# Forgetting attention and multi-head latent attention block with gated output projection

A Trainium2 kernel in Tile, and a series of changes to it. Each change is traced through the code, then its result is given.

The kernel normalises `x`, projects it through `w_in`, runs forget-gated heads and latent-attention heads, gates both and projects them through `w_out` with a residual. Float32 operands are split into high and low F32R parts for the matmuls, and most of the large products are done as seven block products (`p1`, `p2`, `g5`, `g3`, `g7`, `q6`, `p4`) whose partial results are combined from PSUM by the Vector and Scalar engines. Weights stream through `wp` (`raw`, `whi`, `wlo`, three slots each), with some raw tiles in `sp` and `vr`, and most large activations share the 28 slots of pool `sp`. Small steps wait in the deque `todo` and are emitted between the matmuls of a product, or all at once by `drain()`. Tile derives the semaphores from the accesses, so data order, PSUM reuse and slot reuse all follow from the order in which the code emits its instructions.

## The inputs

The reference program's inputs, by name, type and shape:

~~~text
x: float32 [1, 512, 2048]
positions: int32 [1, 512]
g_pre: float32 [1, 2048]
w_in: float32 [1, 2048, 6472]
g_q_latent: float32 [1, 768]
w_uq: float32 [1, 768, 1536]
g_kv_latent: float32 [1, 512]
w_ukv: float32 [1, 512, 2048]
b_forget: float32 [1, 8]
w_out: float32 [1, 2048, 2048]
g_post: float32 [1, 2048]
~~~

## The kernel

This version passes the check below. Parts that the changes do not touch are left out, as marked.

~~~python
import math
from collections import deque
from contextlib import ExitStack
import numpy as np
import concourse.bass as bass
import concourse.tile as tile
from concourse import mybir
from concourse._compat import with_exitstack
from concourse.masks import make_causal_mask, make_identity
F32 = mybir.dt.float32
F32R = mybir.dt.float32r
I32 = mybir.dt.int32
AF = mybir.ActivationFunctionType
ALU = mybir.AluOpType
AX = mybir.AxisListType
P = 128
D = 2048
S = 512
NT = S // P
NK = D // P
HW = 128
NH = 8
NOPE, ROPE, DV = 128, 64, 128
QK = NOPE + ROPE
QR, KVR = 768, 512
EPS = 1e-6
THETA = 10000.0
NEG = -3.0e38
O_KV = QR
O_KR = O_KV + KVR
O_GM = O_KR + ROPE
O_FQ = O_GM + NH * DV
O_FK = O_FQ + NH * HW
O_FV = O_FK + NH * HW
O_F = O_FV + NH * HW
O_GF = O_F + NH
SC_M = QK**-0.5
SC_F = HW**-0.5
RND = 12582912.0
L4 = KVR // 2
KL = L4 + ROPE
HALF = S // 2
NSLOT = 28
# ... lines 44 to 51 left out
TURN = split_const(2 * math.pi, 8, 5)
BIG_TURN = split_const(2 * math.pi * 4096, 6, 6)
# ... lines 54 to 70 left out
):
    nc = tc.nc
    pe, act, dve, pool = nc.tensor, nc.scalar, nc.vector, nc.gpsimd
    cst = ctx.enter_context(tc.tile_pool(name="cst", bufs=1))
    sp = ctx.enter_context(tc.tile_pool(name="sp", bufs=NSLOT))
    wp = ctx.enter_context(tc.tile_pool(name="wp", bufs=3))
    inner = ctx.enter_context(ExitStack())
    tb = inner.enter_context(tc.tile_pool(name="tb", bufs=1))
    tp = inner.enter_context(tc.tile_pool(name="tp", bufs=4))
    heads_room = ctx.enter_context(ExitStack())
    v_room = ctx.enter_context(ExitStack())
    vr = v_room.enter_context(tc.tile_pool(name="vr", bufs=5))
    dr = ctx.enter_context(tc.tile_pool(name="dr", bufs=1, space=bass.MemoryType.DRAM))
    ps = ctx.enter_context(tc.tile_pool(name="ps", bufs=4, space=bass.MemoryType.PSUM))
    def slot(name, dt=F32, shape=(P, 2, S)):
        return sp.tile(list(shape), dt, tag="s", name=name)
    def bank(tag, name, bufs):
        return ps.tile([P, 512], F32, tag=tag, name=name, bufs=bufs)
    def proj_bank(name):
        return bank("pj", name, 4)
    def att_bank(name):
        return bank("at", name, 3)
    def tmp(name, n=S):
        return tp.tile([P, n], F32, tag="t", name=name)
# ... lines 95 to 99 left out
    def whole_block(wholes, i, src, scale=None):
# ... lines 101 to 105 left out
        return to
    def in_order(*instructions):
        for i in instructions:
            tc.keep_in_program_order(i)
    def split_into(hi, lo, src, scale=None, pin=False):
# ... lines 111 to 118 left out
        if pin:
            in_order(a, b)
    def mm3(o, ah, al, bh, bl, first, last, **kw):
        pe.matmul(o, ah, bh, start=first, stop=False, **kw)
# ... lines 123 to 129 left out
    warm = cst.tile([P, P], F32, name="warm")
    dve.memset(warm, 0.0)
    wb = att_bank("warm")
    def idle(n):
        for i in range(n):
            pe.matmul(wb[:, :P], warm, warm, start=True, stop=True)
    idle(6)
    gains = cst.tile([NK, P], F32, name="gains")
    xk = [None] * NK
    xsq = []
    def load_x_part(c):
        both = slot(f"xa{c}", shape=(P, NT, 256))
        nc.sync.dma_start(both, x[0, :, c * 256 : (c + 1) * 256].rearrange("(t p) c -> p t c", p=P))
        for k in range(2):
            xk[2 * c + k] = [both[:, t, k * P : (k + 1) * P] for t in range(NT)]
        xsq.append([both[:, t, :] for t in range(NT)])
    first_x = slot("xa0", shape=(P, 2, NT, P))
    def load_x_tile(k):
        nc.sync.dma_start(first_x[:, k], x[0, :, k * P : (k + 1) * P].rearrange("(t p) c -> p t c", p=P))
        xk[k] = [first_x[:, k, t, :] for t in range(NT)]
    xsq.append([first_x[:, :, t, :] for t in range(NT)])
    act.dma_start(gains, g_pre.rearrange("o (k p) -> (o k) p", p=P))
    ident = cst.tile([P, P], F32, name="ident")
    make_identity(nc, ident)
    rows_mask = cst.tile([P, S], F32, name="mask")
    pool.memset(rows_mask[:, : S - P], 0.0)
    mask = rows_mask[:, S - P :]
    make_causal_mask(nc, mask, mask_val=NEG)
    ones_r = cst.tile([P, P], F32R, name="ones")
    ones = ones_r.bitcast(F32)
    pool.memset(ones, 1.0)
    small = cst.tile([P, 2], F32, name="small")
    half, dummy = small[:, 0:1], small[:, 1:2]
# ... lines 163 to 172 left out
    more = []
    needs, follow = {}, {}
    def raw_tile(i):
        if i in up_chunks:
            return slot(f"raw{i}", shape=(P, 1024))
        pool = more[0] if more and (i - more[1]) % 6 < 3 else wp
        return pool.tile([P, 1024], F32, tag="raw", name=f"raw{i}", bufs=3)
    def fill(i, raw):
        raws[i] = raw
        to = raw.rearrange("p (k c) -> p k c", k=2)
        first, second = chunks[i][0]
        if first is not None:
            in_order(nc.sync.dma_start(to, first))
        if second is not None:
            pool.dma_start(to, second, accum_op=ALU.add)
    def load(i, small=None):
        w, cols, k, n, width = chunks[i]
        assert state["step"] >= needs.get(i, -3) + 2
        if cols == "chain":
            return
        if cols is None:
            raw = raw_tile(i)
            for a, b in alike(raw, w):
                nc.sync.dma_start(a, b)
            raws[i] = raw
            if k is not None:
                second = slot(f"second{i}")
                nc.sync.dma_start(second, k)
                raws[i] = raw, second.rearrange("p k c -> p (k c)")
            return
        if i < 2:
            raw = slot(f"raw{i}", shape=(P, 1024))
        else:
            raw = raw_tile(i)
        v = raw[:, : n * width].rearrange("p (k c) -> p k c", k=n)
        for at, off, cnt in cols:
            (nc.sync if cnt >= P or small is None else small).dma_start(
                v[:, :, at : at + cnt],
                w[0, k * P : (k + n) * P, off : off + cnt].rearrange("(k p) c -> p k c", p=P),
            )
        raws[i] = raw
# ... lines 214 to 218 left out
    def divide(i):
# ... lines 220 to 223 left out
        hi = wp.tile([P, 1024], F32R, tag="whi", name=f"whi{i}")
        lo = wp.tile([P, 1024], F32R, tag="wlo", name=f"wlo{i}")
# ... lines 226 to 228 left out
        if i in follow:
            fill(follow[i], raw)
    state = {"loaded": 0, "divided": 0, "tiles": 0, "step": -1, "pace": 4}
    def prepare(i):
# ... lines 233 to 246 left out
    def alike(to, w):
        if len(w.shape) == 4:
            to = to.rearrange("p (k h x) -> p k h x", k=2, h=4)
            return [(to[:, k], w[:, k]) for k in range(2)]
        return [(to if len(w.shape) == 2 else to.rearrange("p (k c) -> p k c", k=2), w)]
    def add_step(n, mark):
        if n > 0:
            to, _, second = bg[n - 1]
            for a, b in alike(to, second):
                pool.dma_start(a, b, accum_op=ALU.add)
        if 0 <= n < len(bg):
            to, first, _ = bg[n]
            for a, b in alike(to, first):
                nc.sync.dma_start(a, b)
        if n + 1 < len(bg):
            nc.sync.dma_start(bg[n + 1][0][0:1, 0:16], mark)
    def sum_blocks(g, block, late, width=512, nj=4):
        n = 2 * width
        for name in ("t7", "t6", "t4", "t5"):
            W[name, g] = [dr.tile([P, n + 16], F32, name=f"{name}{g}{j}")[:, :n] for j in range(nj)]
        for j in range(nj):
            b11, b12, b21, b22 = (block(j, h, c) for h in range(2) for c in range(2))
            t7, t6 = (W[n, g][j].rearrange("p (k c) -> p k c", k=2) for n in ("t7", "t6"))
            for name, first, second in (("t7", b12, b22), ("t5", b11, b12), ("t6", b11, t7), ("t4", b21, t6)):
                if name in late:
                    W[name, g][j] = (W["t6", g][j], b21) if name == "t4" else (first, second)
                else:
                    made[name, g, j] = len(bg)
                    bg.append((W[name, g][j], first, second))
    prods = {}
    def add_products(names, plain):
        blocks = {"p1": (0, 0), "p2": (1, 0), "g3": (1, 1)}
        sums = {"p4": "t4", "q6": "t6", "g5": "t5", "g7": "t7"}
        for name, g in names:
            first = len(chunks)
            if name in blocks:
                plain(g, *blocks[name])
            else:
                for j, w in enumerate(W[sums[name], g]):
# ... lines 286 to 291 left out
                    chunks.append((w, None, second, 2, 512))
            prods[name, g] = range(first, len(chunks))
    AT = {"v": O_FV, "g": O_GF, "l": 0, "m": O_GM}
    def in_block(g, j, h, c):
# ... lines 296 to 298 left out
    def up_block(h, c):
        rows = w_ukv[0, 2 * P * h : 2 * P * (h + 1), :]
        return rows.rearrange("(k p) (h x) -> p k h x", p=P, x=NOPE + DV)[:, :, 4 * c : 4 * c + 4, NOPE:]
    sum_blocks("u", lambda j, h, c: up_block(h, c), (), nj=1)
    SEVEN = [(n, "u") for n in ("p1", "p2", "p4", "q6", "g7", "g5", "g3")]
    def plain_up(g, h, c):
        chunks.append((up_block(h, c), None, None, 2, 512))
    def plain_in(g, h, c):
        add_chunks(w_in, [(0, AT[g] + 512 * c, 512)], 8, 2, 512, 8 * h)
# ... lines 308 to 310 left out
    def add_chain(gs, name, first, second):
        for g in gs:
            prods[name, g] = range(len(chunks), len(chunks) + 4)
            for j in range(4):
                i = len(chunks)
# ... lines 316 to 319 left out
    def add_plain(gs, name, h, c):
        for g in gs:
            prods[name, g] = range(len(chunks), len(chunks) + 4)
            for j in range(4):
                chunks.append((in_block(g, j, h, c), None, None, 2, 512))
    B11, B12, B21, B22 = ((h, c) for h in range(2) for c in range(2))
    REST = ("g3", B22, None), ("g7", None, B12), ("q6", None, B11), ("p4", None, B21)
    def add_fox(p, n):
        at = {"q": O_FQ, "k": O_FK}[n] + 256 * (3 - p)
        fox[p][n] = add_chunks(w_in, [(0, at, 256)], NK, 4, 256)
# ... lines 330 to 377 left out
    def out_rows(pair):
        return (2 * pair + NH) % (2 * NH) * P
    def out_cols(c):
        n = 512 * (2 * (c % 2) + c // 2)
        return slice(n, n + 512)
    def out_block(pair, cols):
        o = out_rows(pair)
        return w_out[0, o : o + 2 * P, cols].rearrange("(k p) c -> p k c", p=P)
# ... lines 386 to 392 left out
    def add_out(g, h, c):
        for pair in (K1, K2)[h]:
            add_chunks(w_out, [(0, out_cols(2 * g + c).start, 512)], 2, 2, 512, out_rows(pair) // P)
# ... lines 396 to 402 left out
    gcol = cst.tile([P, NK + 10], F32, name="gcol")
# ... lines 404 to 423 left out
    ssq = cst.tile([P, NT, 8], F32, name="ssq")
# ... lines 425 to 437 left out
    rcol = cst.tile([P, NT], F32, name="rcol")
    rrow = tb.tile([P, S], F32, name="rrow")
    def make_rcol():
        v = cst.tile([P, NT], F32, name="v_pre")
        dve.tensor_reduce(out=v, in_=ssq, op=ALU.add, axis=AX.X)
        dve.tensor_scalar(out=v, in0=v, scalar1=1.0 / D, scalar2=EPS, op0=ALU.mult, op1=ALU.add)
        t = cst.tile([P, NT], F32, name="t_pre")
# ... lines 445 to 447 left out
    def diagonals(y, name):
        yh, yl = (cst.tile([P, NT], F32R, name=f"{name}{s}") for s in "hl")
        split_into(yh, yl, y)
        dh, dl = (tp.tile([P, S], F32R, tag="t", name=f"{name}d{s}") for s in "hl")
# ... lines 452 to 458 left out
    def make_row(out, name, dh, dl):
        pb = att_bank(name)
        pe.matmul(pb, ones_r, dh, start=True, stop=False)
        pe.matmul(pb, ones_r, dl, start=False, stop=True)
        dve.tensor_copy(out, pb)
# ... lines 464 to 468 left out
    def wait(n):
        todo.extend([lambda: None] * n)
    def drain():
        while todo:
            todo.popleft()()
    def set_pace(n):
        state.update(pace=n, tiles=0)
    def paced(w):
# ... lines 477 to 535 left out
    def cols(a, n=P):
        return lambda w, j: w[:, j, a : a + n]
    two = [cols(0), cols(P)]
    class Head:
# ... lines 540 to 545 left out
        def scores(self, b):
# ... lines 547 to 558 left out
            st = pp.tile([P, 3], F32, tag="st", name=f"st{self.name}{b}", bufs=4)
            p = pp.tile([P, n], F32, tag=f"p{b}", name=f"p{self.name}{b}")
            to, src, row = p, s[:, :n], rows_mask[:, S - n :]
            if self.fox is not None:
                row = self.fox[b]
                if len(row.shape) == 3:
                    to, src = (a.rearrange("p (b c) -> p b c", c=P) for a in (to, src))
            dve.tensor_tensor_reduce(
# ... lines 567 to 577 left out
        def flip(self, kb):
# ... lines 579 to 582 left out
            if kb == NT - 1:
                p3 = pp.tile([P, P], F32, tag="p3t", name=f"pd{self.name}")
# ... lines 585 to 587 left out
            hi = pp.tile([P, S], F32R, tag="ph", name=f"ph{self.name}{kb}", bufs=3)
            lo = pp.tile([P, S], F32R, tag="pl", name=f"pl{self.name}{kb}", bufs=3)
# ... lines 590 to 617 left out
    def gate_of(o, g, name):
        t = tmp(f"gh{name}")
        dve.scalar_tensor_tensor(out=t, in0=o, scalar=0.5, in1=rrow, op0=ALU.mult, op1=ALU.mult)
        act.activation(g, t, AF.Tanh)
        dve.scalar_tensor_tensor(out=g, in0=g, scalar=1.0, in1=t, op0=ALU.add, op1=ALU.mult)
        return g
    bcol = cst.tile([P, 1], F32, name="bcol")
    pool.memset(bcol, 0.0)
    nc.sync.dma_start(bcol[ROPE : ROPE + NH, :], b_forget.rearrange("o h -> h o"))
    rf = tb.tile([P, S], F32, name="rf")
    pool.memset(rf, 0.0)
    c_dram = dr.tile([NH, S], F32, name="c_dram")
    R = slice(ROPE, ROPE + NH)
# ... lines 631 to 635 left out
            for a, b in ((c[0].start, L4), (c[0].start + ROPE, KL)):
                m = ROPE if b < KL else NH
                dve.tensor_scalar(
                    out=r[:, a : a + m], in0=o[t][:, b : b + m], scalar1=rcol[:, t : t + 1], scalar2=None,
                    op0=ALU.mult,
                )
        return r
    def forget_sums(r):
        zu, wl, dz = (slot(f"f{i}") for i in "zwd")
        z, u, w, ln, d, zrow = (a[R, i, :] for a in (zu, wl, dz) for i in range(2))
        n = ROPE + NH
        def rows():
            pt = att_bank("rf")
            for t in range(NT):
                pe.transpose(pt[:n, t * P : (t + 1) * P], r[:, t * n : (t + 1) * n], ident)
            dve.tensor_copy(rf[:n, :], pt[:n, :])
        def number(to, src, a, op, b=None, op2=None):
            return lambda: dve.tensor_scalar(
                out=to, in0=src, scalar1=a, scalar2=b, op0=op, **({"op1": op2} if op2 else {})
            )
        def two(to, x, y, op):
            return lambda: dve.tensor_tensor(out=to, in0=x, in1=y, op=op)
        def both(to, x, a, y, op0, op1):
            return lambda: dve.scalar_tensor_tensor(out=to, in0=x, scalar=a, in1=y, op0=op0, op1=op1)
        def logs():
            act.activation(ln, w, AF.Ln)
            act.activation(dummy, warm[:, 0:1], AF.Exp)
        def scan():
            pool.memset(zrow, 0.0)
            dve.tensor_tensor_scan(rf[R, :], z, zrow, 0.0, op0=ALU.add, op1=ALU.add)
            nc.sync.dma_start(c_dram, rf[R, :])
        return [
            rows,
            number(z, rf[R, :], bcol[R, :], ALU.add),
            both(u, z, -1.0, z, ALU.mult, ALU.min),
            lambda: act.activation(u, u, AF.Exp),
            number(w, u, 1.0, ALU.add),
            logs,
            number(w, w, -1.0, ALU.add),
            number(d, w, 1e-30, ALU.max),
            lambda: dve.reciprocal(d, d),
# ... lines 677 to 685 left out
    def load_keys(h, wholes):
        both = slot(f"nk{h}")
        nc.sync.dma_start(both[:, 0, :], c_dram[h : h + 1, :].to_broadcast([P, S]))
        nc.sync.dma_start(both[:, 1, :HALF], c_dram[h : h + 1, :HALF].to_broadcast([P, HALF]))
        return both, wholes[:, 1, h % 2 * P : (h % 2 + 1) * P]
    def forget_keys(both, first):
        full, less = (both[:, i, :].rearrange("p (b c) -> p b c", b=NT) for i in range(2))
        for to, src in ((first, 0), (less[:, 3, :], 1), (less[:, 2, :], 2), (full[:, 3, :], 3)):
            in_order(dve.tensor_tensor(out=to, in0=full[:, src, :], in1=mask, op=ALU.add))
        return first, less[:, 0::3, :], both[:, 1, : 3 * P], both[:, 0, :]
    cosT = tb.tile([P, S], F32, name="cosT")
    sinT = tb.tile([P, S], F32, name="sinT")
    def rotary_tables():
        ifc = cst.tile([P, 2], F32, name="ifc")
        nc.sync.dma_start(ifc, inv_freq)
        rows = cst.tile([P, 3, P], F32, name="angles")
        r, n1, n2 = (rows[:, i, :] for i in range(3))
        for b in range(NT):
            nc.sync.dma_start(
                r[32 * b : 32 * (b + 1), :].bitcast(I32),
                positions[:, b * P : (b + 1) * P].to_broadcast([32, P]),
            )
        steps = []
        def angles():
            dve.tensor_copy(n1, r.bitcast(I32))
            dve.tensor_scalar(out=r, in0=n1, scalar1=ifc[:, 0:1], scalar2=None, op0=ALU.mult)
        steps.append(angles)
        def turns(n, c):
            def step():
                dve.tensor_scalar(out=n, in0=r, scalar1=1.0 / c, scalar2=RND, op0=ALU.mult, op1=ALU.add)
                dve.tensor_scalar(out=n, in0=n, scalar1=-RND, scalar2=None, op0=ALU.add)
            steps.append(step)
        def take(n, parts):
            for c in parts:
                steps.append(
                    lambda c=c: dve.scalar_tensor_tensor(
                        out=r, in0=n, scalar=-c, in1=r, op0=ALU.mult, op1=ALU.add
                    )
                )
        turns(n1, 2 * math.pi * 4096)
        take(n1, BIG_TURN[:4])
        turns(n2, 2 * math.pi)
        take(n2, TURN[:3])
        take(n1, BIG_TURN[4:])
        take(n2, TURN[3:])
        turns(n1, 2 * math.pi)
        take(n1, TURN[:4])
        to = dr.tile([P, 3 * P], F32, name="tables")
        def sines():
            lim = 3.1415925
            dve.tensor_scalar(out=r, in0=r, scalar1=lim, scalar2=-lim, op0=ALU.min, op1=ALU.max)
            act.activation(n2, r, AF.Sin, scale=-1.0)
            dve.scalar_tensor_tensor(out=n1, in0=r, scalar=-1.0, in1=r, op0=ALU.mult, op1=ALU.max)
            act.activation(r, r, AF.Sin)
            act.activation(n1, n1, AF.Sin, scale=-1.0, bias=half)
            pool.dma_start(to, rows.rearrange("p n c -> p (n c)"))
        def spread():
            for g in range(4):
                for table, n in ((sinT, 2 * (g % 2)), (cosT, 1)):
                    nc.sync.dma_start(
                        table[32 * g : 32 * (g + 1), :].rearrange("f (b c) -> f b c", b=NT),
                        to[:, n * P : (n + 1) * P].rearrange("(b f) c -> f b c", b=NT),
                    )
        return [*steps, sines, spread]
# ... lines 750 to 762 left out
    def operand_steps(of, j, pair, names, raw_of, place):
# ... lines 764 to 779 left out
        for n in names:
            if n == "sums":
                steps += [
                    lambda: make("g5", "a21", "a22"),
                    lambda: make("q6", "a11", "g5"),
                    lambda: part("g5"),
                    lambda: part("q6"),
                    lambda: make("g3", "a12", "q6"),
                    lambda: part("g3"),
                    lambda: make("g7", "a21", "a11"),
                    lambda: part("g7"),
# ... lines 791 to 794 left out
    def part_slot(name):
        return slot(name, F32R)
    def head_steps(j, names, raw_of, place):
        return operand_steps("o", j, (o_of[K1[j]], o_of[K2[j]]), names, raw_of, place)
    away = {}
    def away_steps(of, j, pair, plain=(), keep=None):
# ... lines 801 to 803 left out
        def put(names, src):
            to = dr.tile([P, S * len(names)], F32, name=f"away{of}{names[0]}{j}")
            pool.dma_start(to.rearrange("p (h c) -> p h c", c=HALF), src)
            for i, n in enumerate(names):
                away[n, of, j] = to[:, i * S : (i + 1) * S]
# ... lines 809 to 832 left out
    def fetch(n, of, j):
        if beside:
            both = beside[0].tile([P, 2, S], F32R, tag="c", name=f"b{of}{n}{j}", bufs=8)
# ... lines 836 to 839 left out
    def part_fetched(n, of, j):
        both = oper[n, of][j]
        split_into(both[:, 0], both[:, 1], both[:, 1].bitcast(F32), pin=True)
    def divisions(n, of):
        return [lambda j=j: part_fetched(n, of, j) for j in range(2 if of == "o" else 4)]
    def along(a, b):
        return [lambda x=x, y=y: (x(), y()) for x, y in zip(a, b)]
    def fetches(n, of):
        return [lambda j=j: fetch(n, of, j) for j in range(2 if of == "o" else 4)]
    def operand(n, of):
        def parts(kk, t):
            return [oper[n, of][kk // 2][:, x, kk % 2, t * P : (t + 1) * P] for x in range(2)]
        return parts
    def product(name, g, parts, o, first, last, rate=1, at=None, held=0, side=(), turned=False):
        side = deque(side)
        kk = 0
        def step(j, kk, t, hi, lo):
# ... lines 857 to 862 left out
            for f in range(2):
# ... lines 864 to 867 left out
                )
        rng = list(prods[name, g])
        for i in rng[: len(rng) - held]:
            hi, lo = chunk(i)
# ... lines 872 to 889 left out
    def x_steps(j):
        pair = []
        def whole(h, i):
            if not pair:
                pair.extend(slot(f"xr{n}{j}") for n in range(2))
            k = 2 * j + 8 * h + i
            dve.tensor_tensor(out=pair[h][:, i, :], in0=hh[k].bitcast(F32), in1=hl[k].bitcast(F32), op=ALU.add)
            if h and i:
                todo.extendleft(reversed(away_steps("m", j, pair, keep="g5")))
        return [lambda h=h, i=i: whole(h, i) for h in range(2) for i in range(2)]
    o_of = []
# ... lines 901 to 915 left out
    def fox_k(p, wholes):
        kb = [proj_bank(f"fk{p}{i}") for i in range(2)]
        proj_T(fox[p]["k"], [(kb[i], P, two[i]) for i in range(2)], hh, hl)
        k = []
        for i in range(2):
            t = tmp(f"fkt{p}{i}")
            dve.tensor_tensor(out=t, in0=kb[i], in1=rrow, op=ALU.mult)
            k.append(split(t, f"fk{p}{i}"))
            whole_block(wholes, 2 + i, t)
        return k
    v_tiles = {}
    def v_pair(name):
        if name not in v_tiles:
            v_tiles[name] = [
                tuple(
                    pp.tile([P, 256], F32R, tag="v" + s, name=f"{name}{s}{t}", bufs=6) for s in "hl"
                )
                for t in range(NT - 1)
            ] + [pp.tile([P, 256], F32, tag="v3", name=f"{name}3", bufs=2)]
        return v_tiles[name]
    def values_into(tiles, parts, scale=None):
# ... lines 937 to 941 left out
        else:
            in_order(act.mul(tiles[NT - 1], parts[NT - 1], scale[NT - 1]))
    def values_of(name):
        tiles = v_tiles.pop(name)
# ... lines 946 to 949 left out
    def rotary_key():
        a, b = rotate(rf, ROPE, 1.0, "k")
        dve.tensor_tensor(out=a[:ROPE, :], in0=a[:ROPE, :], in1=b[:ROPE, :], op=ALU.add)
        k = a[:ROPE, :]
        both = slot("kr", F32R)
        krh, krl = (both[:, i, :] for i in range(2))
        keys_turned.extend((krh, krl))
        act.copy(krh[:ROPE, :], k)
        act.copy(krw[:ROPE, :], k[:, :P])
        hi = krh[:ROPE, :].bitcast(F32)
        for half in range(2):
            dve.tensor_tensor(
                out=krl[half * ROPE : (half + 1) * ROPE, :], in0=k, in1=hi, op=ALU.subtract
            )
        dve.tensor_copy(krh[ROPE:, :], hi)
        dve.tensor_copy(krw[ROPE:, :], k[:, :P])
# ... lines 966 to 971 left out
    def x_wide(half, tokens):
        ts = slice(tokens * P, tokens * P + HALF)
        return lambda kk: (hh[8 * half + kk][:, ts], hl[8 * half + kk][:, ts])
    def sums_wide(n):
        return lambda kk: [oper[n, "m"][kk // 2][:, x, kk % 2, :] for x in range(2)]
    def v_slot(pair):
        return slot(f"fv{pair}", shape=(P, NT, 256))
    def load_v(pair, both):
        in_order(nc.sync.dma_start(both, v_away[pair].rearrange("p (t c) -> p t c", t=NT)))
        return both
    def split_v(pair, both):
# ... lines 983 to 987 left out
    def gate_step(h):
        g = gate_slots[h // 2][:, h % 2, :]
        gate_of(g, g, f"f{h}")
    v_away = [dr.tile([P, NT * 256], F32, name=f"v_away{i}") for i in range(4)]
    def v_block(name):
        return vr.tile([P, 2, S], F32, tag="c", name=name, bufs=4)
    def v_out(c, tokens, half):
        for i in range(2):
            to = v_away[2 * half + i].rearrange("p (t c) -> p t c", t=NT)[:, 2 * tokens : 2 * tokens + 2, :]
            pool.dma_start(to, c[:, :, 256 * i : 256 * (i + 1)])
    def two_of(make, name):
        return [make(f"{name}{i}") for i in range(2)]
# ... lines 1000 to 1002 left out
    make_rcol()
    rft = forget_parts(vb)
    l4 = slot("l4", shape=(P, NT, L4))
    for t in range(NT):
        act.copy(l4[:, t, :], vb[t][:, :L4])
    l4_away = dr.tile([P, NT * L4], F32, name="l4_away")
    pool.dma_start(l4_away, l4.rearrange("p t c -> p (t c)"))
    dg = diagonals(rcol, "rrow")
    fs = forget_sums(rft)
    wait(2)
    todo.append(lambda: make_row(rrow, "rrow", *dg))
    set_pace(1000)
    todo.append(fs[0])
    todo.extend([*x_steps(0), *x_steps(1)])
    places = [(g, j) for g in "vg" for j in range(4)]
    for g, j in places[:5]:
        fill(prods["p1", g][j], vr.tile([P, 1024], F32, tag="raw", name=f"raw{g}{j}", bufs=5))
    q0 = fox_q(0, [att_bank("fq00"), bank("pv", "fq01", 1)], v_block)
    for g, j in places[5:]:
        fill(prods["p1", g][j], wp.tile([P, 1024], F32, tag="raw", name=f"raw{g}{j}", bufs=3))
    drain()
    todo.extend([*x_steps(2), *x_steps(3)])
    f3, f5, f6, f7 = (fetches(n, "m") for n in ("g3", "g5", "q6", "g7"))
    d3, d5, d6, d7 = (divisions(n, "m") for n in ("g3", "g5", "q6", "g7"))
    to = {}
    def fold(a):
        return a.rearrange("p (f c) -> p f c", f=2)
    def place(g, c, half):
        if g == "v":
            b = to[c, half] = v_block(f"vc{c}{half}")
            to[g, c, half] = [b[:, t, :] for t in range(2)]
            return
        if (g, c) not in to:
            to[g, c] = [slot(f"{g}c{2 * c + t}") for t in range(2)]
            if g == "l":
                raws_of[1 + 2 * c : 3 + 2 * c] = to[g, c]
        to[g, c, half] = [b[:, :, half * HALF : (half + 1) * HALF] for b in to[g, c]]
    def put(g, c, half, o, op, base=None):
        for t in range(2):
            out = to[g, c, half][t]
            add = to[g, *base][t] if base else out
            src = o[t] if g == "v" else fold(o[t])
            if op == "copy":
                act.copy(out, src)
            elif op == "less":
                dve.tensor_tensor(out=out, in0=add, in1=src, op=ALU.subtract)
            else:
                dve.tensor_tensor(out=out, in0=src, in1=add, op=op)
    def one(name, g, o, first=True, rate=1, side=()):
        wide = g != "v"
        if name[0] == "p":
            at = {"p1": (0, 0), "p2": (1, 0), "p4": (1, 2)}[name]
            parts = (x_wide if wide else x_block)(*at)
        else:
            parts = sums_wide(name) if wide else operand(name, "m")
        product(name, g, parts, o, first, True, rate, turned=wide, side=side)
    def banks(n, g, last):
        return [att_bank(f"{g}{n}0"), bank("pv", f"{g}{n}1", 1)] if last else two_of(att_bank, f"{g}{n}")
    P1 = 0, 1
    def products(gs, between, out=lambda g, c, half: None):
        G, C, B = {}, {}, {}
        for name in ("g5", "g3", "g7", "q6", "p4"):
            for g in gs:
                bank_of = G if name in ("g5", "g3") else B if name == "p4" else C
                if name in ("g5", "p4"):
                    bank_of[g] = banks(name, g, g == gs[1])
                elif name == "g7":
                    C[g] = two_of(proj_bank, f"{g}c")
                rate, side = between.get((name, g), (1, ()))
                one(name, g, bank_of[g], name in ("g5", "g7", "p4"), rate, side)
                if name == "g5":
                    place(g, 1, 1)
                    put(g, 1, 1, G[g], ALU.subtract, P1)
                elif name == "g3":
                    place(g, 1, 0)
                    put(g, 1, 0, G[g], ALU.subtract, P1)
                elif name == "g7":
                    put(g, 1, 0, C[g], "less")
                elif name == "q6":
                    put(g, 1, 0, C[g], ALU.add)
                    out(g, 1, 0)
                    put(g, 1, 1, C[g], ALU.add)
                    out(g, 1, 1)
                    put(g, 0, 1, C[g], "less")
                else:
                    put(g, 0, 1, B[g], ALU.add)
                    out(g, 0, 1)
                between.get((name, g, "after"), lambda: None)()
    def out_of(g, c, half):
        if g == "v":
            v_out(to.pop((c, half)), half, c)
    A = {g: two_of(proj_bank, f"{g}a") for g in "vg"}
    for g in "vg":
        one("p1", g, A[g])
        place(g, *P1)
        put(g, *P1, A[g], "copy")
    drain()
    for g in "vg":
        one("p2", g, A[g], False, side=f3 if g == "g" else ())
        place(g, 0, 0)
        put(g, 0, 0, A[g], "copy")
        out_of(g, 0, 0)
    products(
        "vg",
        {
            ("g5", "v"): (1, d3), ("g5", "g"): (1, f7), ("g3", "g", "after"): lambda: todo.extend([*fs[1:], *rotary_tables()]),
            ("g3", "v"): (1, d7), ("g3", "g"): (1, f6), ("g7", "v"): (1, d6),
        },
        out_of,
    )
    drain()
    gate_slots += [*to["g", 0], *to["g", 1]]
    to.clear()
    q, wholes = fox_q_parts(0, q0)
    v_room.close()
    keys = [load_keys(6 + i, wholes) for i in range(2)]
    pp = heads_room.enter_context(tc.tile_pool(name="pp", bufs=2, reuse_waits="tile"))
    set_pace(6)
    wait(4)
    todo.extend(lambda h=h: gate_step(h) for h in (6, 7))
    k = fox_k(0, wholes)
    drain()
    wait(2)
    heads = None
    for p in range(4):
        if p:
            todo.extend(lambda h=h: gate_step(h) for h in (6 - 2 * p, 7 - 2 * p))
            q, wholes = fox_q_parts(p, fox_q(p, two_of(proj_bank, f"fq{p}"), slot))
            drain()
            keys = [load_keys(2 * (3 - p) + i, wholes) for i in range(2)]
# ... lines 1133 to 1142 left out
        if p == 2:
            nc.sync.dma_start(gains[0:6, :], g_q.rearrange("o (k p) -> (o k) p", p=P))
            nc.sync.dma_start(gains[6:10, :], g_kv.rearrange("o (k p) -> (o k) p", p=P))
            make_gcol(gains, NK, 10)
        vs = values_of(f"fv{3 - p}")
# ... lines 1148 to 1159 left out
        if p == 0:
            todo.insert(12, lambda vt=vt: load_v(3, vt))
            todo.append(later)
    o_of.extend(gate_slots)
    LAT = (("q", (4, 5, 0, 1, 2, 3), QR), ("k", (8, 9, 6, 7), KVR))
    raws_of = [None] * 5
    rcol2 = cst.tile([P, NT], F32, name="rcol2")
    dve.tensor_tensor(out=rcol2, in0=rcol, in1=rcol, op=ALU.mult)
    def raw(i):
        return raws_of[(i // 2 + 1) % 5][:, i % 2, :]
# ... lines 1170 to 1179 left out
    qcol, nqcol = (cst.tile([P, NT], F32, name=n) for n in ("qcol", "nqcol"))
    def latent_stats(j):
        for s in stats_steps(j):
            s()
    def stats_steps(j):
        name, _, width = LAT[j]
        acc = accs[:, j, :]
        v, y, w = (cst.tile([P, NT], F32, name=f"lat{name}_{s}") for s in "vyw")
# ... lines 1188 to 1198 left out
        def root():
            act.sqrt(w, v)
# ... lines 1201 to 1212 left out
    def latent_row(j):
        make_row(accs[:, j, :], f"lr{LAT[j][0]}", *lat_diag[j])
    latents = {}
    def latent_part(i):
# ... lines 1217 to 1220 left out
        dve.scalar_tensor_tensor(
            out=raw(i), in0=raw(i), scalar=gcol[:, NK + i : NK + i + 1], in1=accs[:, j, :],
            op0=ALU.mult, op1=ALU.mult,
        )
        latents[i] = split(raw(i), f"ln{i}")
    set_pace(1000)
    A = {g: two_of(proj_bank, f"{g}a") for g in "lm"}
    for g in "lm":
        one("p1", g, A[g])
        place(g, *P1)
        put(g, *P1, A[g], "copy")
    drain()
    for i in (*prods["g5", "l"], prods["g5", "m"][0]):
        fill(i, slot(f"rawl{i}", shape=(P, 1024)))
    l4 = slot("l4b", shape=(P, NT, L4))
    nc.sync.dma_start(l4, l4_away.rearrange("p (t c) -> p t c", t=NT))
    rotary_key()
    enqueue_values(heads)
    one("p2", "l", A["l"], False, 2)
    drain()
    place("l", 0, 0)
    put("l", 0, 0, A["l"], "copy")
    heads_room.close()
    room = ctx.enter_context(ExitStack())
    beside.append(room.enter_context(tc.tile_pool(name="rw", bufs=8, reuse_waits="tile")))
    for f in f5:
        f()
    raws_of[0] = slot("lat4")
    accs = slot("ls")
    lb = [att_bank(f"l4{i}") for i in range(2)]
    for i in range(2):
        for t in range(NT):
            pe.transpose(lb[i][:, t * P : (t + 1) * P], l4[:, t, i * P : (i + 1) * P], ident)
        latent(8 + i, lb[i])
    one("p2", "m", A["m"], False, side=[lambda: None, *d5[:2], lambda: (d5[2](), d5[3]())])
    place("m", 0, 0)
    put("m", 0, 0, A["m"], "copy")
    for j in (1, 0):
        todo.append(
            lambda j=j: todo.extendleft(
# ... lines 1261 to 1264 left out
    def later_latents():
        todo.extend(lambda i=i: latent(i, raw(i)) for i in range(4, 8))
        todo.extend([*s1, lambda: latent_part(4), lambda: latent_part(5)])
    def first_latents():
        todo.extend(lambda i=i: latent_part(i) for i in range(4))
        todo.append(lambda: latent_row(1))
        todo.extend(lambda i=i: latent_part(i) for i in range(6, 10))
    products(
        "lm",
        {
            ("g5", "l"): (1, f3), ("g5", "m"): (1, d3), ("g3", "l"): (1, f7), ("g3", "m"): (1, d7),
            ("g7", "l"): (1, f6), ("g7", "m"): (1, d6), ("q6", "m", "after"): later_latents,
            ("p4", "l", "after"): first_latents, ("p4", "m"): (2, ()),
        },
    )
    drain()
    gm = [*to["m", 0], *to["m", 1]]
    o_of.extend(gm)
    beside.clear()
    room.close()
    todo.extend(lambda i=i: latent(i, raw(i)) for i in range(4))
    todo.append(lambda: latent_stats(0))
    def gate_later(h):
        g = gm[h // 2][:, h % 2, :]
        todo.append(lambda: gate_of(g, g, f"m{h}"))
    set_pace(3.3)
    pp = heads_room.enter_context(tc.tile_pool(name="pp", bufs=2, reuse_waits="tile"))
    qnh, qnl = zip(*(latents[i] for i in LAT[0][1]))
    knh, knl = zip(*(latents[i] for i in range(6, 10)))
    def sub(to, x, y, op=ALU.subtract):
        for t in range(2):
            dve.tensor_tensor(out=to[:, t, :], in0=x[t], in1=y[t], op=op)
    def halves(a):
        return [a[:, t, :] for t in range(2)]
    todo.extend(operand_steps("u", 0, (raws_of[4], raws_of[0]), ("sums",), tmp, part_slot))
    def latent_x(half, tokens):
        def parts(kk, t):
            ts = slice((tokens + t) * P, (tokens + t + 1) * P)
            return knh[2 * half + kk][:, ts], knl[2 * half + kk][:, ts]
        return parts
    def up_product(name, parts, o, first):
        (i,) = prods[name, "u"]
        hi, lo = chunk(i, ahead_load=6)
        for j in range(2):
            for t in range(2):
                mm3(o[t], *parts(j, t), hi[:, j, :], lo[:, j, :], first and j == 0, j == 1, skip_group_check=True)
            pump(2)
            paced(hi)
    def mla_q(p):
        qb = [proj_bank(f"mq{p}{i}") for i in range(3)]
        proj_T(mla[p]["q"], [(qb[i], P, cols(i * P)) for i in range(3)], qnh, qnl, 2, 6)
        q = [[split(qb[i], f"mq{p}{i}", first=P)] for i in range(2)]
        wholes = slot(f"mw{p}")
        qw = [[whole_block(wholes, i, qb[i])] for i in range(2)]
        a, b = rotate(qb[2], P, 1.0, f"q{p}")
        dve.tensor_tensor(out=a, in0=a, in1=b, op=ALU.add)
        turned = slot(f"rq{p}", F32R)
        for i in range(2):
            r = turned[:, i, :]
            hi, lo = (slice(ROPE * h, ROPE * (h + 1)) for h in (i, 1 - i))
            split_into(r[hi, :], r[lo, :], a[hi, :])
            q[i].append((r, None))
            qw[i].append(r.bitcast(F32))
        return q, qw, wholes
# ... lines 1329 to 1336 left out
        values_into(v_pair(f"mv{p}"), parts)
        for h, v in zip(heads, values_of(f"mv{p}")):
            h.v = v
        enqueue_values(heads)
    up = {}
    for p in range(4):
        if p == 3:
            first = divisions("a11", "o") + [s for j in (2, 3) for s in head_steps(j, ("a11",), tmp, part_slot)]
            for i, s in enumerate(first):
                todo.insert(4 * i + 3, s)
        q, qw, wholes = mla_q(p)
        if p == 0:
            A = [proj_bank("uA0"), bank("pv", "uA1", 1)]
            up_product("p1", latent_x(0, 0), A, True)
            p1 = slot("up1")
            for t in range(2):
                act.copy(p1[:, t, :], A[t])
            p1 = halves(p1)
        elif p == 1:
            G = two_of(proj_bank, "uG")
            up_product("g5", operand("g5", "u"), G, True)
            sub(up[1, 1], G, halves(up[1, 1]), ALU.add)
        elif p == 2:
            for f in (*fetches("a11", "o"), *fetches("a12", "o")):
                f()
# ... lines 1362 to 1376 left out
        if p == 0:
            C = two_of(proj_bank, "uC")
# ... lines 1379 to 1385 left out
            B = two_of(proj_bank, "uB")
# ... lines 1387 to 1394 left out
        elif p == 1:
            up_product("g3", operand("g3", "u"), G, False)
            sub(up[0, 1], G, halves(up[0, 1]), ALU.add)
        mla_values(p)
    og = [[None] * 4 for _ in range(NT)]
    sso = cst.tile([P, NT, 4], F32, name="sso")
    SQ = [(0, 1, 3, 2)] * 2 + [(0, 1, 2, 3)] * 2
    LAST, PART = 1, 384
    def piece(t, c):
        return (0, slice(t * P, (t + 1) * P), out_cols(c))
    def late(name, dt=F32, shape=(P, 2, S)):
        return op.tile(list(shape), dt, tag="e", name=name)
    og_of, xr_of, gp = {}, {}, {}
    def square(t, c, o):
        jt = op.tile([P, S], F32, tag="sq", name=f"osq{c}{t}", bufs=1)
# ... lines 1410 to 1418 left out
    def finish_slowly(t, c, to, y):
        act.mul(to, og[t][c], y)
        pool.dma_start(to, x[piece(t, c)], accum_op=ALU.add)
        nc.sync.dma_start(out[piece(t, c)], to)
    def finish(t, last, o):
        few = cst.tile([P, 5], F32, name=f"fin{t}")
# ... lines 1425 to 1436 left out
        if t == LAST:
            mix = att_bank("mix")
            scaler = op.tile([P, P], F32, tag="sc", name="scaler", bufs=1)
# ... lines 1440 to 1442 left out
        for i, c in enumerate((0, 1, 3, 2)):
# ... lines 1444 to 1452 left out
            if i < 2 and t != LAST:
                act.mul(to, og[t][c], y)
                pool.tensor_tensor(out=to, in0=to, in1=xr[t][c], op=ALU.add)
            else:
                dve.scalar_tensor_tensor(out=to, in0=og[t][c], scalar=y, in1=xr[t][c], op0=ALU.mult, op1=ALU.add)
            nc.sync.dma_start(out[piece(t, c)], to)
        if t == LAST:
            to, c = rest
            dve.scalar_tensor_tensor(
                out=to[:, PART:], in0=og[t][c][:, PART:], scalar=y, in1=xr[t][c][:, PART:], op0=ALU.mult, op1=ALU.add
            )
            nc.sync.dma_start(out[piece(t, c)][:, PART:], to[:, PART:])
    xr = [[None] * 4 for _ in range(NT)]
    def load_xr(t):
        for c in range(4):
            if c % 2 == 0:
                xr_of[t] = late(f"xr{t}{c}")
            xr[t][c] = xr_of[t][:, c % 2, :]
            nc.sync.dma_start(xr[t][c], x[piece(t, c)])
    def done_with(t0, c, o, homes={}):
        for t in range(2):
# ... lines 1474 to 1476 left out
    def load_gp(c):
        gp[c] = gps[c // 2][:, c % 2, :]
        nc.sync.dma_start(gp[c], g_post[:, out_cols(c)].to_broadcast([P, 512]))
    todo.extendleft(head_steps(2, ("a12",), tmp, part_slot))
    A, A2 = ([proj_bank(f"oa{g}{t}") for t in range(2)] for g in range(2))
# ... lines 1482 to 1496 left out
    op = ctx.enter_context(tc.tile_pool(name="op", bufs=8, reuse_waits="tile"))
# ... lines 1498 to 1504 left out
    B = [att_bank(f"ob0{t}") for t in range(2)]
# ... lines 1506 to 1529 left out
    def end(g, v, G, home):
        sub(v, G, halves(v), ALU.add)
        done_with(0, 2 * g + 1, halves(v), {1: home})
    C = [proj_bank(f"oc{t}") for t in range(2)]
    G = [att_bank(f"od{t}") for t in range(2)]
# ... lines 1535 to 1547 left out
_INS = [
# ... lines 1549 to 1551 left out
_OUTS = [((1, S, D), "float32")]
def rotary_constants():
    f = (THETA ** (-np.arange(0, ROPE, 2) / ROPE)).astype(np.float32)
    sign = np.repeat(np.array([1.0, -1.0, 1.0, -1.0], np.float32), ROPE // 2)
    return np.ascontiguousarray(np.stack([np.tile(f, 4), sign], axis=1))
def kernel(**inputs):
# ... lines 1558 to 1563 left out
    for name in [*_INS, "inv_freq"]:
        a = rotary_constants() if name == "inv_freq" else np.ascontiguousarray(inputs[name])
        arrays[f"in_{name}_dram"] = a
        args.append(nc.dram_tensor(f"in_{name}_dram", a.shape, _mybir.dt.from_np(a.dtype), kind="ExternalInput").ap())
    for i, (shape, dtype) in enumerate(_OUTS):
        dt = _mybir.dt.from_np(np.dtype(dtype))
        args.append(nc.dram_tensor(f"out_{i}_dram", shape, dt, kind="ExternalOutput").ap())
# ... lines 1571 to 1575 left out
~~~

## The check

Each version is built for the chip and then run in the instruction-level simulator with its race detector on. The run must end, and the outputs must be finite and agree with the reference within bounds. A version can fail by a data race (a PSUM bank conflict among them), a semaphore race, a deadlock, NaN or inf, wrong values, a read of memory that it has not written, or a refusal by the build. The simulator fills memory that was never written with NaN and refuses most reads of bytes that still belong to an earlier tile. Tile gives a tile its slot at its first write; tiles of one tag take their slots in the order in which the code first writes them, while other ready work may be reordered; a deadlock over slots is found when the kernel is built.

## Change 1, to the kernel above

This one passes the check and is taken as given; a later change starts from it.

~~~diff
--- before.py
+++ after.py
@@ -182,7 +182,7 @@
         to = raw.rearrange("p (k c) -> p k c", k=2)
         first, second = chunks[i][0]
         if first is not None:
-            in_order(nc.sync.dma_start(to, first))
+            nc.sync.dma_start(to, first)
         if second is not None:
             pool.dma_start(to, second, accum_op=ALU.add)
     def load(i, small=None):
@@ -645,6 +645,7 @@
         z, u, w, ln, d, zrow = (a[R, i, :] for a in (zu, wl, dz) for i in range(2))
         n = ROPE + NH
         def rows():
+            pool.memset(zrow, 0.0)
             pt = att_bank("rf")
             for t in range(NT):
                 pe.transpose(pt[:n, t * P : (t + 1) * P], r[:, t * n : (t + 1) * n], ident)
@@ -661,7 +662,6 @@
             act.activation(ln, w, AF.Ln)
             act.activation(dummy, warm[:, 0:1], AF.Exp)
         def scan():
-            pool.memset(zrow, 0.0)
             dve.tensor_tensor_scan(rf[R, :], z, zrow, 0.0, op0=ALU.add, op1=ALU.add)
             nc.sync.dma_start(c_dram, rf[R, :])
         return [
@@ -1012,6 +1012,7 @@
     wait(2)
     todo.append(lambda: make_row(rrow, "rrow", *dg))
     set_pace(1000)
+    rot = rotary_tables()
     todo.append(fs[0])
     todo.extend([*x_steps(0), *x_steps(1)])
     places = [(g, j) for g in "vg" for j in range(4)]
@@ -1097,6 +1098,7 @@
         place(g, *P1)
         put(g, *P1, A[g], "copy")
     drain()
+    todo.extend(fs[1:])
     for g in "vg":
         one("p2", g, A[g], False, side=f3 if g == "g" else ())
         place(g, 0, 0)
@@ -1105,7 +1107,7 @@
     products(
         "vg",
         {
-            ("g5", "v"): (1, d3), ("g5", "g"): (1, f7), ("g3", "g", "after"): lambda: todo.extend([*fs[1:], *rotary_tables()]),
+            ("g5", "v"): (1, d3), ("g5", "g"): (1, f7), ("g5", "g", "after"): lambda: todo.extend(rot),
             ("g3", "v"): (1, d7), ("g3", "g"): (1, f6), ("g7", "v"): (1, d6),
         },
         out_of,
@@ -1117,7 +1119,7 @@
     v_room.close()
     keys = [load_keys(6 + i, wholes) for i in range(2)]
     pp = heads_room.enter_context(tc.tile_pool(name="pp", bufs=2, reuse_waits="tile"))
-    set_pace(6)
+    set_pace(3.7)
     wait(4)
     todo.extend(lambda h=h: gate_step(h) for h in (6, 7))
     k = fox_k(0, wholes)
@@ -1230,8 +1232,8 @@
         place(g, *P1)
         put(g, *P1, A[g], "copy")
     drain()
-    for i in (*prods["g5", "l"], prods["g5", "m"][0]):
-        fill(i, slot(f"rawl{i}", shape=(P, 1024)))
+    for j in range(4):
+        fill(prods["g5", "l"][j], slot(f"rawl{j}", shape=(P, 1024)))
     l4 = slot("l4b", shape=(P, NT, L4))
     nc.sync.dma_start(l4, l4_away.rearrange("p (t c) -> p t c", t=NT))
     rotary_key()
@@ -1245,6 +1247,7 @@
     beside.append(room.enter_context(tc.tile_pool(name="rw", bufs=8, reuse_waits="tile")))
     for f in f5:
         f()
+    fill(prods["g5", "m"][0], beside[0].tile([P, 1024], F32, tag="raw", name="rawm0", bufs=1))
     raws_of[0] = slot("lat4")
     accs = slot("ls")
     lb = [att_bank(f"l4{i}") for i in range(2)]
@@ -1287,7 +1290,7 @@
     def gate_later(h):
         g = gm[h // 2][:, h % 2, :]
         todo.append(lambda: gate_of(g, g, f"m{h}"))
-    set_pace(3.3)
+    set_pace(4.5)
     pp = heads_room.enter_context(tc.tile_pool(name="pp", bufs=2, reuse_waits="tile"))
     qnh, qnl = zip(*(latents[i] for i in LAT[0][1]))
     knh, knl = zip(*(latents[i] for i in range(6, 10)))
@@ -1346,6 +1349,7 @@
                 todo.insert(4 * i + 3, s)
         q, qw, wholes = mla_q(p)
         if p == 0:
+            set_pace(4.5)
             A = [proj_bank("uA0"), bank("pv", "uA1", 1)]
             up_product("p1", latent_x(0, 0), A, True)
             p1 = slot("up1")
~~~

## Change 2, on top of change 1

~~~diff
--- before.py
+++ after.py
@@ -182,7 +182,7 @@
         to = raw.rearrange("p (k c) -> p k c", k=2)
         first, second = chunks[i][0]
         if first is not None:
-            nc.sync.dma_start(to, first)
+            in_order(nc.sync.dma_start(to, first))
         if second is not None:
             pool.dma_start(to, second, accum_op=ALU.add)
     def load(i, small=None):
@@ -645,7 +645,6 @@
         z, u, w, ln, d, zrow = (a[R, i, :] for a in (zu, wl, dz) for i in range(2))
         n = ROPE + NH
         def rows():
-            pool.memset(zrow, 0.0)
             pt = att_bank("rf")
             for t in range(NT):
                 pe.transpose(pt[:n, t * P : (t + 1) * P], r[:, t * n : (t + 1) * n], ident)
@@ -662,6 +661,7 @@
             act.activation(ln, w, AF.Ln)
             act.activation(dummy, warm[:, 0:1], AF.Exp)
         def scan():
+            pool.memset(zrow, 0.0)
             dve.tensor_tensor_scan(rf[R, :], z, zrow, 0.0, op0=ALU.add, op1=ALU.add)
             nc.sync.dma_start(c_dram, rf[R, :])
         return [
@@ -1232,8 +1232,8 @@
         place(g, *P1)
         put(g, *P1, A[g], "copy")
     drain()
-    for j in range(4):
-        fill(prods["g5", "l"][j], slot(f"rawl{j}", shape=(P, 1024)))
+    for i in (*prods["g5", "l"], prods["g5", "m"][0]):
+        fill(i, slot(f"rawl{i}", shape=(P, 1024)))
     l4 = slot("l4b", shape=(P, NT, L4))
     nc.sync.dma_start(l4, l4_away.rearrange("p (t c) -> p t c", t=NT))
     rotary_key()
@@ -1247,7 +1247,6 @@
     beside.append(room.enter_context(tc.tile_pool(name="rw", bufs=8, reuse_waits="tile")))
     for f in f5:
         f()
-    fill(prods["g5", "m"][0], beside[0].tile([P, 1024], F32, tag="raw", name="rawm0", bufs=1))
     raws_of[0] = slot("lat4")
     accs = slot("ls")
     lb = [att_bank(f"l4{i}") for i in range(2)]
~~~

The change restores the pinned DMA in `fill`, the `zrow` memset in `scan` and the `slot` tiles for the `g5` fills, keeping the earlier `fs[1:]`, the earlier `rotary_tables` and the new paces. Two things are to be checked: whether the 28 `sp` slots suffice with `zu`, `wl` and `dz` written from the `p2` products on, and whether `ifc` and `rows` keep their early-loaded contents until `rot` reads them.

`fs[1]` first writes `zu`, `number(w, u, 1.0, ALU.add)` writes `wl`, and `number(d, w, 1e-30, ALU.max)`, seventh of `fs[1:]`, writes `dz`. They enter an empty queue before `p2`, and sixteen chunks (`p2` and `g5`, for `v` and `g`) pass before `put("g", 1, 1, ...)` asks for `gc2` and `gc3`. With 16 `hh`/`hl` tiles, `gc0`, `gc1`, four `g5` operands and four from `f3`, the sum is at least 29. A tile left over waits for `scan`, or for `g5` to give up its operands, and neither needs a later `sp` tile. At `gc3`, 16 + 4 + 4 + 4 = 28 fit. `zrow` is zeroed in `scan` just ahead of its read.

`ifc` and `angles` come from `cst` with `bufs=1`, and `rotary_tables` is called once, so no second tile asks for their slots. One DMA fills `ifc`; four fill the 4 × 32 = 128 partitions of `r`. Tile holds `angles()` until they land, and both tiles stay live until their last accesses in `rot`. The early contents survive.

Verdict: it passes the check.

Result: the version passed the check.

## Change 3, to the kernel above

~~~diff
--- before.py
+++ after.py
@@ -645,6 +645,7 @@
         z, u, w, ln, d, zrow = (a[R, i, :] for a in (zu, wl, dz) for i in range(2))
         n = ROPE + NH
         def rows():
+            pool.memset(zrow, 0.0)
             pt = att_bank("rf")
             for t in range(NT):
                 pe.transpose(pt[:n, t * P : (t + 1) * P], r[:, t * n : (t + 1) * n], ident)
@@ -1012,6 +1013,7 @@
     wait(2)
     todo.append(lambda: make_row(rrow, "rrow", *dg))
     set_pace(1000)
+    rot = rotary_tables()
     todo.append(fs[0])
     todo.extend([*x_steps(0), *x_steps(1)])
     places = [(g, j) for g in "vg" for j in range(4)]
@@ -1117,7 +1119,7 @@
     v_room.close()
     keys = [load_keys(6 + i, wholes) for i in range(2)]
     pp = heads_room.enter_context(tc.tile_pool(name="pp", bufs=2, reuse_waits="tile"))
-    set_pace(6)
+    set_pace(3.7)
     wait(4)
     todo.extend(lambda h=h: gate_step(h) for h in (6, 7))
     k = fox_k(0, wholes)
@@ -1230,8 +1232,8 @@
         place(g, *P1)
         put(g, *P1, A[g], "copy")
     drain()
-    for i in (*prods["g5", "l"], prods["g5", "m"][0]):
-        fill(i, slot(f"rawl{i}", shape=(P, 1024)))
+    for j in range(4):
+        fill(prods["g5", "l"][j], slot(f"rawl{j}", shape=(P, 1024)))
     l4 = slot("l4b", shape=(P, NT, L4))
     nc.sync.dma_start(l4, l4_away.rearrange("p (t c) -> p t c", t=NT))
     rotary_key()
@@ -1245,6 +1247,7 @@
     beside.append(room.enter_context(tc.tile_pool(name="rw", bufs=8, reuse_waits="tile")))
     for f in f5:
         f()
+    fill(prods["g5", "m"][0], beside[0].tile([P, 1024], F32, tag="raw", name="rawm0", bufs=1))
     raws_of[0] = slot("lat4")
     accs = slot("ls")
     lb = [att_bank(f"l4{i}") for i in range(2)]
~~~

The change adds a `zrow` memset in `rows`, an early `rotary_tables` call beside the existing one, a pace of 3.7, and a `rw` tile for the first `g5` chunk of `m`. Two things are to be checked: whether the later `rotary_tables` call can obtain its single-buffered `cst` tiles after the earlier call wrote its own, and whether `dz` can hold an `sp` slot from `rows` through `scan`.

The early `rotary_tables()` writes `ifc` with one DMA and `r` with four. Its steps go to `rot`, which this diff does not queue, so those tiles' accessors are the DMAs alone and they are released when these end. The call in the `("g3", "g", "after")` hook can then take the `bufs=1` slots of `cst`. That place holds.

`rows` is emitted no later than the `drain()` before `p1`, and its memset gives `dz` an `sp` slot. `scan` is still queued only in that hook, behind `put("g", 1, 1, ...)`, which first writes `gc2` and `gc3`. At that put `sp` holds `hh`/`hl` (16), the `f3` and `f7` tiles (8), `gc0` to `gc2` (3) and `dz` (1), all 28, and `gc3` has none.

`dz` waits for `scan`; `scan` reads `zu`, whose first write stands behind `gc3` in the tag. The `f3` tiles wait for `g3` of `g`, whose bank `G["g"]` must first be read into `gc3`; the `f7` tiles wait for `g7`, whose weights queue behind in `whi`. Nothing moves: the build deadlocks.

Verdict: it deadlocks.

Result: the version deadlocked.

~~~text
DeadlockException: Deadlock detected!
Tile raw73_2403 (needed by I-2404, InstDMACopy from kernel.py::209) is waiting for a slot of tag 'raw' of pool 'wp' (bufs=3); all of that tag's slots are held by rawg1_851, rawg2_853, rawg3_855.
Tile gc3_1518 (needed by I-1520, InstTensorTensor from kernel.py::1052) is waiting for a slot of tag 's' of pool 'sp' (bufs=28); all of that tag's slots are held by bmg30_1214, bmg31_1244, bmg32_1275, bmg33_1306, bmg70_1422, bmg71_1453, bmg72_1484, bmg73_1515, fd_669, gc0_1105, gc1_1106, gc2_1517, h0_201, h10_435, h11_467, h12_491, h13_523, h14_547, h15_579, h1_213, h2_233, h3_261, h4_285, h5_313, h6_321, h7_354, h8_378, h9_411.
[cut]
~~~

## Change 4, to the kernel above

~~~diff
--- before.py
+++ after.py
@@ -645,6 +645,7 @@
         z, u, w, ln, d, zrow = (a[R, i, :] for a in (zu, wl, dz) for i in range(2))
         n = ROPE + NH
         def rows():
+            pool.memset(zrow, 0.0)
             pt = att_bank("rf")
             for t in range(NT):
                 pe.transpose(pt[:n, t * P : (t + 1) * P], r[:, t * n : (t + 1) * n], ident)
@@ -661,7 +662,6 @@
             act.activation(ln, w, AF.Ln)
             act.activation(dummy, warm[:, 0:1], AF.Exp)
         def scan():
-            pool.memset(zrow, 0.0)
             dve.tensor_tensor_scan(rf[R, :], z, zrow, 0.0, op0=ALU.add, op1=ALU.add)
             nc.sync.dma_start(c_dram, rf[R, :])
         return [
@@ -1117,7 +1117,7 @@
     v_room.close()
     keys = [load_keys(6 + i, wholes) for i in range(2)]
     pp = heads_room.enter_context(tc.tile_pool(name="pp", bufs=2, reuse_waits="tile"))
-    set_pace(6)
+    set_pace(7)
     wait(4)
     todo.extend(lambda h=h: gate_step(h) for h in (6, 7))
     k = fox_k(0, wholes)
@@ -1287,7 +1287,7 @@
     def gate_later(h):
         g = gm[h // 2][:, h % 2, :]
         todo.append(lambda: gate_of(g, g, f"m{h}"))
-    set_pace(3.3)
+    set_pace(2.8)
     pp = heads_room.enter_context(tc.tile_pool(name="pp", bufs=2, reuse_waits="tile"))
     qnh, qnl = zip(*(latents[i] for i in LAT[0][1]))
     knh, knl = zip(*(latents[i] for i in range(6, 10)))
~~~

The change moves `pool.memset(zrow, 0.0)` from `scan` to the head of `rows` and sets two paces to 7 and 2.8. Two things are to be checked: whether the steps queued in `todo` at the new paces are all emitted before the code that uses their results, and whether `dz` can keep an `sp` slot, with `zrow` intact, from `rows` until `scan` while other tiles are served.

`set_pace(7)` and `set_pace(2.8)` both stand after `products("vg", ...)` and the `drain()` that ends it. The gate steps for heads 6 and 7, queued under the first, are emitted no later than the `drain()` that follows `k = fox_k(0, wholes)`. Neither pace touches the first product group, where the slots run out.

The memset in `rows`, which is `fs[0]`, is emitted before `p1`, and `dz` holds an `sp` slot from there. `scan` is queued in the `("g3", "g", "after")` hook. Between them `put("g", 1, 1, ...)` asks for `gc2` and `gc3`. The 28 slots are 16 for `hh`/`hl`, four from `f3`, four from `f7`, `gc0`, `gc1`, `gc2` and `dz`; `gc3` waits.

`dz` is freed by `scan`, which needs `zu`, first written behind `gc3` in the tag's order. The `f3` tiles need `g3` of `g`, which cannot add to `G["g"]` until that bank is read into `gc3`. The `f7` tiles need `g7`, whose weights are behind in `whi`. `hh`, `hl` and the `gc` tiles have later readers, so the build deadlocks.

Verdict: it deadlocks.

Result: the version deadlocked.

~~~text
DeadlockException: Deadlock detected!
Tile raw73_2394 (needed by I-2395, InstDMACopy from kernel.py::209) is waiting for a slot of tag 'raw' of pool 'wp' (bufs=3); all of that tag's slots are held by rawg1_843, rawg2_845, rawg3_847.
Tile gc3_1510 (needed by I-1512, InstTensorTensor from kernel.py::1050) is waiting for a slot of tag 's' of pool 'sp' (bufs=28); all of that tag's slots are held by bmg30_1206, bmg31_1236, bmg32_1267, bmg33_1298, bmg70_1414, bmg71_1445, bmg72_1476, bmg73_1507, fd_669, gc0_1097, gc1_1098, gc2_1509, h0_201, h10_435, h11_467, h12_491, h13_523, h14_547, h15_579, h1_213, h2_233, h3_261, h4_285, h5_313, h6_321, h7_354, h8_378, h9_411.
[cut]
~~~
